# Two-layer forward pass with attention, state-space mixing and feed-forward stages

A Trainium2 kernel in Tile, and a series of changes to it. Each change is traced through the code, then its result is given.

The kernel streams each weight matrix from HBM in chunks and splits it into F32R high and low parts, so that several matmuls into PSUM give close to fp32 products. A list of units runs in order; each unit's `evac` drains PSUM on ScalarE or VectorE and may append generator jobs to `fg`, which is stepped only at its head, while `bg` and `slow` hold background work. Jobs publish their products in `P.XT`, and `need` steps the queues until a missing key appears. Row norms come from `rstd`, an integer seed followed by three Newton iterations. Dependencies recorded per tile access supply the semaphores between engines and the release of tile slots.

## The inputs

The reference program's inputs, by name, type and shape:

~~~text
x: float32 [1, 256, 2048]
p: float32 [1, 1, 256, 256]
g_mix_pre: float32 [1, 2048]
w_in: float32 [1, 2048, 10240]
w_branch_a: float32 [1, 512, 2048]
w_branch_b: float32 [1, 512, 2048]
w_out: float32 [1, 2048, 2048]
g_mix_post: float32 [1, 2048]
g_ffn_pre: float32 [1, 2048]
w_up: float32 [1, 2048, 11264]
conv_w: float32 [1, 3, 11264]
conv_b: float32 [1, 11264]
w_down: float32 [1, 5632, 2048]
g_ffn_post: float32 [1, 2048]
w_ple_in: float32 [1, 256, 2048]
w_ple_gate: float32 [1, 2048, 2048]
attn_norm_g_2: float32 [1, 2048]
w_in_2: float32 [1, 2048, 5888]
b_in_2: float32 [1, 5888]
attn_sinks_2: float32 [1, 16]
ssm_a_re_2: float32 [1, 32, 64]
ssm_a_im_2: float32 [1, 32, 64]
ssm_log_dt_2: float32 [1, 32]
ssm_b_re_2: float32 [1, 32, 64, 16]
ssm_b_im_2: float32 [1, 32, 64, 16]
ssm_c_re_2: float32 [1, 32, 16, 64]
ssm_c_im_2: float32 [1, 32, 16, 64]
ssm_d_2: float32 [1, 512]
w_glu_2: float32 [1, 512, 1024]
b_glu_2: float32 [1, 1024]
w_branch_attn_2: float32 [1, 1024, 2048]
w_branch_ssm_2: float32 [1, 512, 2048]
w_out_2: float32 [1, 2048, 2048]
ffn_norm_g_2: float32 [1, 2048]
w_up_2: float32 [1, 2048, 11264]
conv_w_2: float32 [1, 3, 5632]
conv_b_2: float32 [1, 5632]
w_down_2: float32 [1, 5632, 2048]
final_norm_g_2: float32 [2048]
~~~

## The kernel

This version passes the check below. Parts that the changes do not touch are left out, as marked.

~~~python
import math
from collections import deque
from contextlib import ExitStack
import numpy as np
import concourse.bass as bass
import concourse.tile as tile
from concourse import mybir
F32 = mybir.dt.float32
F32R = mybir.dt.float32r
BF16 = mybir.dt.bfloat16
I32 = mybir.dt.int32
AF = mybir.ActivationFunctionType
OP = mybir.AluOpType
AX = mybir.AxisListType
PSUM = bass.MemoryType.PSUM
D = 2048
DFF = 5632
EPS = 1e-6
BIG = 3e32
NB = DFF // 512
RAW_BUFS = 4
HL_BUFS = 4
LEAD = 3
T4_BUFS = 25
SLOW_BUDGET = 1.7
DEBT = 4.0
WARM = (4, 2, 3)
FIRST_SIZES = [1, 1, 2, 2, 2, 2, 2, 2, 2]
X_PIECES = {3: [2], 4: [3], 5: [4], 6: [5], 7: [6], 8: [7]}
BG_AT_ONCE = 2
def shape_constants():
    i = np.arange(128)
    d = (i[:, None] - i[None, :]).astype(np.float64)
    blocks = []
    for dil in (1, 4, 16):
        diag = np.where((d >= 0) & (d % dil == 0), d, BIG)
        off = d + 128
        off = np.where((off % dil == 0) & ((off <= 128) if dil == 1 else True), off, BIG)
        blocks += [off, diag]
    tri = (i[:, None] >= i[None, :]).astype(np.float64)
    ones = np.ones((128, 128))
    before = np.where(i[:, None] < i[None, :], 0.0, -1e30)
    neg = np.concatenate([before, np.zeros((128, 128)), before], 1)
    diag2 = np.where(d >= 0, d, BIG)
    off2 = np.where(d < 0, d + 128, BIG)
    par = np.zeros((128, 128))
    par[:, 0] = (i // 16) % 2 == 0
    par[:, 1] = (i // 16) % 2 == 1
    return np.concatenate(blocks + [tri, ones, neg, off2, diag2, np.eye(128), par], 1).astype(np.float32)
# ... lines 50 to 52 left out
def operand(x):
    return x[:, 0], x[:, 1], x
class Unit:
    def __init__(self, chunks, n, evac, pre=None, turned=False, mid=None, tail=0):
        self.mid, self.tail, self.kept = mid, tail, []
        self.chunks, self.n, self.evac, self.pre, self.turned = chunks, n, evac, pre, turned
        self.kh = 1024 // n if turned else 2
        self.banks = n // 128 if turned else 2
# ... lines 61 to 78 left out
    def products(self, nc, ps, ops, hi, lo, first, end, order):
        nk, n = len(ops), self.n
        if self.turned:
            for k, t in order:
                s = slice(t * 128, t * 128 + 128)
                nc.tensor.matmul(ps[t], hi[:, k, s], ops[k][2], start=first and k == 0, stop=False)
            for k, t in order:
                s = slice(t * 128, t * 128 + 128)
                nc.tensor.matmul(ps[t][:, 0:256], lo[:, k, s], ops[k][0], start=False, stop=end and k == nk - 1)
            return
        for k, t in order:
            xh, xl, _ = ops[k]
            s = slice(t * 128, t * 128 + 128)
            start, stop = first and k == 0, end and k == nk - 1
            o = ps[t][:, :n]
            nc.tensor.matmul(o, xl[:, s], hi[:, k, :n], start=start, stop=False)
            nc.tensor.matmul(o, xh[:, s], hi[:, k, :n], start=False, stop=False)
            nc.tensor.matmul(o, xh[:, s], lo[:, k, :n], start=False, stop=stop)
class Prog:
    def __init__(self, tc, ctx, ins, out, tap=None):
        self.tc, self.nc, self.ins, self.out = tc, tc.nc, ins, out
        self.tap = tap or (lambda *a: None)
        pool = lambda name, bufs=1, **k: ctx.enter_context(tc.tile_pool(name=name, bufs=bufs, **k))
# ... lines 102 to 121 left out
    def name(self, s):
        self.n += 1
        return f"{s}_{self.n}"
    def t4(self, shape, dt=F32, name="t"):
        return self.p_t4.tile(shape, dt, name=self.name(name), tag="t4")
    def b16(self, shape, name="b"):
        return self.p_b16.tile(shape, F32, name=self.name(name), tag="b16")
    def sm(self, shape, name="s", dt=F32, bufs=4):
        return self.p_sm.tile(shape, dt, name=self.name(name), tag=f"sm{name}", bufs=bufs)
    def const(self, shape, name, dt=F32):
        return self.p_c.tile(shape, dt, name=name)
    def tp(self, shape):
        return self.p_tp.tile(shape, F32, name=self.name("tp"), tag="tp")
    def ms(self, shape):
        return self.p_ms.tile(shape, F32, name=self.name("ms"), tag="ms")
    def advance(self, q):
        while q:
            try:
                next(q[0])
                return
            except StopIteration:
                q.popleft()
    def job(self, gen):
        self.fg.append(gen)
        self.born[gen] = self.hs
    def charge(self, cost):
        self.budget -= cost
    def stage(self, q, job):
        try:
            self.charge(next(job) or 0)
        except StopIteration:
            q.remove(job)
# ... lines 154 to 169 left out
    def need(self, key):
        while key not in self.XT:
            if self.fg:
                self.advance(self.fg)
            else:
                assert self.bg or self.slow, f"nothing makes {key}"
                self.advance(self.bg or self.slow)
        return self.XT[key]
    def ahead(self, keys):
        moved = False
        for k in keys[self.hs:self.hs + 2]:
            if any(x not in self.XT for x in k):
                self.advance(self.fg)
                moved = True
        return moved
    def wait(self, *keys):
        while any(k not in self.XT for k in keys):
            yield
    def drain(self, q):
        while q:
            self.advance(q)
    def unit(self, w, k0, nk, n0, n, xt, evac, pre=None, sizes=None, turned=False, mid=None, tail=0):
        chunks, c = [], 0
        sizes = list(sizes or [])
        while c < nk:
            m = sizes.pop(0) if sizes else min(2048 // n if turned else 4, nk - c)
            chunks.append((w, k0 + c * 128, m, n0, n, [(xt, c + a) if isinstance(xt, str) else xt[c + a] for a in range(m)]))
            c += m
        self.items.append(Unit(chunks, n, evac, pre, turned, mid, tail))
    def call(self, fn):
        self.items.append(fn)
    def run(self, setup):
# ... lines 202 to 208 left out
        def dma(upto):
            while st["dma"] < min(upto, len(chunks)):
# ... lines 211 to 216 left out
                raw = self.p_raw.tile(shape, F32, name=f"raw{i}", tag="raw")
# ... lines 218 to 220 left out
        def split(upto):
            while st["half"] < min(upto, len(halves)):
# ... lines 223 to 227 left out
                hi = self.p_hl.tile([128, kh, 1024 // kh], F32R, name=f"hi{s}", tag="hi")
                lo = self.p_hl.tile([128, kh, 1024 // kh], F32R, name=f"lo{s}", tag="lo")
# ... lines 230 to 237 left out
        for u in self.items:
# ... lines 239 to 244 left out
            for i, c in enumerate(u.chunks):
                _, _, m, _, n, xt = c
                for h in range(0, m, u.kh):
                    ops = [self.need(x) for x in xt[h:h + u.kh]]
                    split(self.hs + 1)
                    if ps is None:
                        ps = [self.p_acc.tile([128, 512], F32, name=self.name("acc"), tag="acc")
# ... lines 252 to 266 left out
    def transpose(self, out, in_):
        n = in_.shape[0]
        self.nc.tensor.transpose(out, in_, self.ident[:n, :n])
    def cols(self, specs, ahead=2, wait=3):
        nc = self.nc
        pend = deque()
        for spec in list(specs) + [None] * ahead:
            if spec is not None:
                rows, dst = spec
                r = self.p_row.tile([128, 128], F32, name=self.name("rows"), tag="rows", bufs=3)
                src = rows if isinstance(rows, bass.AP) else rows[0]
                out = r[:src.shape[0]] if isinstance(rows, bass.AP) else rows[1](r)
                nc.gpsimd.dma_start(out, src)
                pend.append((r, dst))
            if len(pend) > ahead or (spec is None and pend):
# ... lines 282 to 288 left out
    def row_bcast(self, vec):
        r = self.p_row.tile([128, 512], F32, name=self.name("gb"), tag="gb")
        n = vec.shape[-1]
        self.nc.gpsimd.dma_start(r[:, :n], bass.AP(tensor=vec.tensor, offset=vec.offset, ap=[[0, 128], [1, n]]))
        return r
    def split_to(self, dst, src):
        hi, lo = dst
        self.nc.scalar.activation(hi, src, AF.Copy)
        self.nc.vector.tensor_tensor(lo, src, hi.bitcast(F32), op=OP.subtract)
    def xt_job(self, name, kt0, X, gain=None, nk=4):
        nc = self.nc
        for a0 in range(0, nk, 2):
# ... lines 301 to 309 left out
                for a in range(m):
                    k = kt0 + a0 + a
                    nc.scalar.activation(xt[:, a, 0], ps[:, a], AF.Copy, scale=gain[:, k:k + 1])
                for a in range(m):
                    k = kt0 + a0 + a
                    nc.vector.scalar_tensor_tensor(xt[:, a, 1], ps[:, a], gain[:, k:k + 1], xt[:, a, 0].bitcast(F32),
                                                   op0=OP.mult, op1=OP.subtract)
            for a in range(m):
                self.XT[name, kt0 + a0 + a] = operand(xt[:, a])
            yield
    def rstd_begin(self, ss):
        v = self.sm([128, 2], "v")
        self.nc.vector.tensor_reduce(v, ss[:, :, 0:3], axis=AX.X, op=OP.add)
        self.nc.vector.tensor_scalar(v, v, 0.5 / D, 0.5 * EPS, op0=OP.mult, op1=OP.add)
        return v
    def rstd(self, ss, v, name, urgent=True, cols=(0, 1)):
        nc = self.nc
        e = nc.vector if urgent else nc.gpsimd
        if len(cols) == 1:
            ss, v = ss[:, cols[0]:cols[0] + 1], v[:, cols[0]:cols[0] + 1]
        n = len(cols)
        nc.vector.scalar_tensor_tensor(v, ss[:, :, 3], 0.5 / D, v, op0=OP.mult, op1=OP.add)
        y = self.sm([128, n], "y", I32)
        e.tensor_scalar(y, v.bitcast(I32), -0.5, float(0x5F3759DF - (1 << 22) - (1 << 31)), op0=OP.mult, op1=OP.add)
        y = y.bitcast(F32)
        out = self.const([128, n], name)
        for it in range(3):
            t = self.sm([128, n], "nt")
            y2 = out if it == 2 else self.sm([128, n], "ny")
            if urgent:
                for c in [slice(c, c + 1) for c in range(n)]:
                    e.scalar_tensor_tensor(t[:, c], y[:, c], v[:, c], y[:, c], op0=OP.mult, op1=OP.mult)
                for c in [slice(c, c + 1) for c in range(n)]:
                    e.scalar_tensor_tensor(y2[:, c], t[:, c], -1.5, y[:, c], op0=OP.add, op1=OP.mult)
            else:
                e.tensor_tensor(t, y, y, op=OP.mult)
                e.tensor_tensor(t, t, v, op=OP.mult)
                e.tensor_scalar(t, t, -1.5, None, op0=OP.add)
                e.tensor_tensor(y2, t, y, op=OP.mult)
            y = y2
        return out
    def square(self, ss, t, j, x):
        junk = self.p_row.tile([128, 512], BF16, name=self.name("junk"), tag="junk", bufs=1)
        self.nc.scalar.activation(junk[:, :x.shape[-1]], x, AF.Square, accum_out=ss[:, t, j:j + 1])
    def rows(self, r):
        p = self.tp([128, 2, 128])
        for t in range(2):
            self.transpose(p[:, t], r[:, t:t + 1].to_broadcast([128, 128]))
        o = self.p_row.tile([128, 2, 128], F32, name=self.name("R"), tag="gb")
        self.nc.scalar.activation(o, p, AF.Copy)
        return o.rearrange("p t n -> p (t n)")[:, None, :].to_broadcast([128, 2, 256])
    def sum_parts(self, o, ps):
        for a in range(2):
            self.nc.scalar.activation(o[:, a], ps[a][:, 256:512], AF.Copy)
        for a in range(2):
            self.nc.vector.tensor_tensor(o[:, a], o[:, a], ps[a][:, 0:256], op=OP.add)
    def evac_scaled(self, ps, rstd, name):
        o = self.t4([128, 2, 512], name=name)
        for t in range(2):
            self.nc.scalar.activation(o[:, t, :], ps[t], AF.Copy, scale=rstd[:, t:t + 1])
        return o
def first_block(P):
    nc, I = P.nc, P.ins
    w_in = I["w_in"][0]
    S = {}
    C = I["shape_consts"]
    tok = lambda ap: ap.rearrange("(t p) n -> p t n", p=128)
    def setup():
# ... lines 378 to 383 left out
        r = P.p_row.tile([128, 128], F32, name=P.name("rows"), tag="rows", bufs=3)
# ... lines 385 to 387 left out
        def warm_up(n):
            p = P.ms([128, 512])
            for _ in range(n):
                nc.tensor.matmul(p, warm[:, 0, :128], warm[:, 1], start=True, stop=True)
        warm_up(WARM[0])
        S["ss0"] = P.const([128, 2, 4], "ss0")
        P.g_mix = P.const([128, 16], "g_mix")
        p = P.tp([128, 16])
# ... lines 396 to 399 left out
        def before_first():
            P.advance(P.fg)
            warm_up(WARM[2])
        P.items.insert(0, before_first)
    def load_x(dst, n0, n, e=nc.sync):
        e.dma_start(dst[:, :, n0:n0 + n], tok(I["x"][0])[:, :, n0:n0 + n])
    def x_piece(i):
        for j in X_PIECES[i]:
            load_x(S["x"], 256 * j, 256)
    P.pre_dma = {i: (lambda i=i: x_piece(i)) for i in X_PIECES}
    def x_job():
        for j in range(4):
            xj = S["x"][:, :, j * 512:(j + 1) * 512]
            if j == 0:
                for a in range(2):
                    for _ in P.xt_job("u", a, xj[:, :, a * 128:(a + 1) * 128], P.g_mix, nk=1):
                        pass
                yield
                yield from P.xt_job("u", 2, xj[:, :, 256:512], P.g_mix, nk=2)
            else:
                yield from P.xt_job("u", 4 * j, xj, P.g_mix)
        for j in range(4):
            for t in range(2):
                P.square(S["ss0"], t, j, S["x"][:, t, j * 512:(j + 1) * 512])
            yield
        r = P.XT["rstd"] = P.rstd(S["ss0"], P.rstd_begin(S["ss0"]), "rstd0", urgent=False)
        P.XT["rstdq"] = P.const([128, 2], "rstdq")
        nc.vector.tensor_scalar(P.XT["rstdq"], r, 1.0 / math.sqrt(128.0), None, op0=OP.mult)
        yield
        S["cB"] = P.t4([128, 640], name="cB")
        nc.sync.dma_start(S["cB"], C[:, C_TRI:C_TRI + 640])
        S["cA"] = P.t4([128, 768], name="cA")
        nc.sync.dma_start(S["cA"], C[:, C_DIST:C_DIST + 768])
        P.slow.append(columns())
        yield
    def columns():
        rows = lambda ap: ap.rearrange("o (r c) -> (o r) c", c=128)
        P.g_ffn = P.const([128, 16], "g_ffn")
        P.cw1 = P.const([128, 4, 88], "cw1")
        cw = I["conv_w"][0].rearrange("w (r c) -> w r c", c=128)
        specs = [(rows(I["g_ffn_pre"]), P.g_ffn)] + [(cw[w], P.cw1[:, w]) for w in range(3)]
        specs.append((rows(I["conv_b"]), P.cw1[:, 3]))
        yield from P.cols(specs + second_columns(P))
        nc.vector.tensor_scalar(P.bq, P.bq, 0.125, None, op0=OP.mult)
    def alloc_heads(key, how):
        def go():
            S[key] = how()
        return go
    def rows(q):
        if ("R", q) not in S:
            S["R", q] = P.rows(P.need("rstdq" if q else "rstd"))
        return S["R", q]
    def qk(key, n0, q, sizes=None):
        def evac(ps, i):
            o = S[key][:, 2 * i:2 * i + 2]
            P.sum_parts(o, ps)
            def job():
                if ("R", q) not in S:
                    yield
                    yield
                nc.vector.tensor_tensor(o, o, rows(q), op=OP.mult)
                if i:
                    P.XT[key] = True
                yield
            P.job(job())
        def both(ps):
            for i in range(2):
                evac(ps[2 * i:2 * i + 2], i)
        if sizes:
            P.unit(w_in, 0, 16, n0, 512, "u", both, sizes=sizes, turned=True)
        else:
            for i in range(2):
                P.unit(w_in, 0, 16, n0 + 256 * i, 256, "u", lambda ps, i=i: evac(ps, i), turned=True)
    def vv(key, n0):
        def evac(ps):
            for t in range(2):
                nc.scalar.activation(S[key][:, t], ps[t], AF.Copy, scale=P.need("rstd")[:, t:t + 1])
            P.XT[key] = True
        P.unit(w_in, 0, 16, n0, 512, "u", evac)
    def heads4(name):
        return P.t4([128, 4, 256], name=name)
    def stick(h):
# ... lines 482 to 487 left out
        z = P.ms([128, 384])
        nc.tensor.matmul(z[:, 0:256], k[:, h, 0:128], q[:, h, :], start=True, stop=True)
        nc.tensor.matmul(z[:, 256:384], k[:, h, 128:256], q[:, h, 128:256], start=True, stop=True)
        buf = P.t4([128, 2, 384], name="stick")
        zm, sp = buf[:, 0], buf[:, 1]
# ... lines 493 to 499 left out
        r = P.ms([128, 384])
        nc.tensor.matmul(r[:, 0:128], tri, sp[:, 0:128], start=True, stop=True)
        nc.tensor.matmul(r[:, 128:256], tri, sp[:, 128:256], start=True, stop=False)
        nc.tensor.matmul(r[:, 128:256], ones, sp[:, 256:384], start=False, stop=True)
        nc.tensor.matmul(r[:, 256:384], tri, sp[:, 256:384], start=True, stop=True)
        nc.vector.tensor_tensor(zm, zm, r, op=OP.subtract)
        nc.scalar.activation(zm, zm, AF.Exp)
# ... lines 507 to 510 left out
        o = P.ms([128, 256])
        hs = slice(h * 128, (h + 1) * 128)
        nc.tensor.matmul(o[:, 0:128], v[:, 0, hs], zm[:, 0:128], start=True, stop=True)
        nc.tensor.matmul(o[:, 128:256], v[:, 0, hs], zm[:, 128:256], start=True, stop=False)
        nc.tensor.matmul(o[:, 128:256], v[:, 1, hs], zm[:, 256:384], start=False, stop=True)
        P.split_to((yb[:, h % 2, 0], yb[:, h % 2, 1]), o)
        P.XT["yb", h] = operand(yb[:, h % 2])
        yield
    def start_stick():
        P.bg.extend(stick(h) for h in range(4))
    def dilated(s, qt):
# ... lines 522 to 524 left out
        sc = P.t4([128, n], name="sc")
        qs = slice(qt * 128, (qt + 1) * 128)
        parts = [(0, 1, 2)] if qt == 0 else [(0, 1), (2,)]
        for part in parts:
            p = P.ms([128, len(part), nk * 128])
            for i, g in enumerate(part):
                nc.tensor.matmul(p[:, i], S[f"qa{g}"][:, s, qs], S[f"ka{g}"][:, s, 0:nk * 128], start=True, stop=True)
            for i, g in enumerate(part):
                c0 = g * 256
# ... lines 534 to 574 left out
    def alloc_A():
        big = [P.b16([128, 4, 1024], "qkv") for _ in range(2)]
        for i, key in enumerate(A_keys):
            buf = big[i // 4][:, i % 4] if i < 8 else P.t4([128, 1024], name=key)
            S[key] = buf.rearrange("p (h t) -> p h t", h=2 if key[0] == "v" else 4)
# ... lines 580 to 586 left out
    def gate_unit(c, j):
        def evac(ps):
            gates[c, j] = P.evac_scaled(ps, P.need("rstd"), "g" + c)
        P.unit(w_in, 0, 16, 6144 + (2048 if c == "b" else 0) + 512 * j, 512, "u", evac)
    def branch(c, j):
        def pre():
            g = gates[c, j]
            nc.scalar.activation(g, g, AF.Sigmoid)
        def evac(ps):
            g = gates[c, j]
            for t in range(2):
                nc.vector.tensor_tensor(g[:, t], g[:, t], ps[t], op=OP.mult)
            if c == "b":
                ga = gates.pop(("a", j))
                nc.vector.tensor_tensor(ga, ga, g, op=OP.add)
                gates.pop(("b", j))
                P.job(P.xt_job("mix", 4 * j, ga))
# ... lines 604 to 614 left out
    def start_out():
        S["ss1"] = P.const([128, 2, 4], "ss1")
        S["ss2"] = P.const([128, 2, 4], "ss2")
        P.h = P.b16([128, 2, D], "h")
        for j in range(4):
            load_x(P.h, 512 * j, 512)
        pe = P.t4([128, 2, 256], name="p")
        nc.gpsimd.dma_start(pe, tok(I["p"][0, 0]))
        P.job(P.xt_job("p", 0, pe, nk=2))
    def out_unit(j):
        def pre():
            S["gb", j] = P.row_bcast(I["g_mix_post"][0, 512 * j:512 * (j + 1)])
        def evac(ps):
# ... lines 628 to 633 left out
            if j == 2:
                S["v1"] = P.rstd_begin(S["ss1"])
            if j == 3:
                S["rstd1"] = P.rstd(S["ss1"], S["v1"], "rstd1")
                P.job(norm_job(gb))
                P.advance(P.fg)
# ... lines 640 to 642 left out
        P.unit(I["w_out"][0], 0, 16, 512 * j, 512, "mix", evac, pre)
    def normed(name, rstd, fs, gb, gain):
        def add(i):
            if i < 8:
                f, c = fs(i // 2), slice(256 * (i % 2), 256 * (i % 2) + 256)
                for t in range(2):
                    if i >= 6:
                        nc.vector.tensor_tensor(f[:, t, c], f[:, t, c], gb[:, c], op=OP.mult)
                    hi = P.h[:, t, 256 * i:256 * i + 256]
                    nc.vector.scalar_tensor_tensor(hi, f[:, t, c], rstd[:, t:t + 1], hi, op0=OP.mult, op1=OP.add)
        add(0)
        add(1)
        yield
        yield
        for j in range(4):
            for i, _ in enumerate(P.xt_job(name, 4 * j, P.h[:, :, j * 512:(j + 1) * 512], gain)):
                add(2 * j + i + 2)
                if i == 1 and gain is not None:
                    for t in range(2):
                        P.square(S["ss2"], t, j, P.h[:, t, j * 512:(j + 1) * 512])
                yield
    def norm_job(gb):
        yield from normed("h", S["rstd1"], lambda j: fgs[j], gb, P.g_ffn)
        fgs.clear()
        P.XT["rstd_f"] = P.rstd(S["ss2"], P.rstd_begin(S["ss2"]), "rstd2", urgent=False)
        yield
    P.e = {}
    def e_unit(j):
        def evac(ps):
            P.e[j] = P.t4([128, 2, 512], name="e")
            for t in range(2):
                nc.scalar.activation(P.e[j][:, t], ps[t], AF.Copy)
            P.charge(9)
        P.unit(I["w_ple_in"][0], 0, 2, 512 * j, 512, "p", evac, mid=(lambda ps: P.advance(P.fg)) if j % 2 else None)
    P.call(start_out)
    for j in range(4):
        out_unit(j)
    for j in range(2):
        e_unit(j)
    def start_ffn():
        S["f"] = P.b16([128, 2, D], "f")
    def down(ps, j, first, last):
# ... lines 685 to 692 left out
        if last:
            gb = S.pop(("gb", j))
            if j == 2:
                S["v3"] = P.rstd_begin(S["ss3"])
            if j == 3:
                S["rstd3"] = P.rstd(S["ss3"], S["v3"], "rstd3")
                P.job(normed("h2", S["rstd3"], lambda j: S["f"][:, :, 512 * j:512 * (j + 1)], gb, None))
                P.advance(P.fg)
# ... lines 701 to 704 left out
    P.call(lambda: S.__setitem__("ss3", P.const([128, 2, 4], "ss3")))
    ffn(P, I["w_up"][0], I["w_down"][0], "h", lambda: P.need("rstd_f"), lambda: P.cw1, AF.Gelu_apprx_tanh, True, down,
        lambda j: S.__setitem__(("gb", j), P.row_bcast(I["g_ffn_post"][0, 512 * j:512 * (j + 1)])),
        lambda: P.slow.append(P.ssm_params()))
    for j in range(2, 4):
        e_unit(j)
    P.ss_x2 = None
    def ple_unit(j):
        def evac(ps):
            if P.ss_x2 is None:
                P.ss_x2 = P.const([128, 2, 4], "ss4")
            g = P.t4([128, 2, 512], name="ple")
            hj = P.h[:, :, j * 512:(j + 1) * 512]
            e = P.e.pop(j)
            for t in range(2):
                nc.scalar.activation(g[:, t], ps[t], AF.Sigmoid)
                nc.vector.tensor_tensor(g[:, t], g[:, t], e[:, t], op=OP.mult)
                nc.vector.tensor_tensor(hj[:, t], hj[:, t], g[:, t], op=OP.add)
            def job():
                yield from P.xt_job("x2", 4 * j, hj, P.g_attn)
                for t in range(2):
                    P.square(P.ss_x2, t, j, hj[:, t])
                if j == 3:
                    P.XT["rstd_x2"] = P.rstd(P.ss_x2, P.rstd_begin(P.ss_x2), "rstd4", urgent=False)
                yield
            P.job(job())
        P.unit(I["w_ple_gate"][0], 0, 16, 512 * j, 512, "h2", evac)
    for j in range(4):
        ple_unit(j)
def ffn(P, w_up, w_down, xt, rstd, cw, gelu, conv_value, down, last_pre, before_last=None, last_how={}):
    nc = P.nc
    R = {}
    def rows():
        if not R:
            R[0] = P.rows(rstd())
        return R[0]
    def conv(src, dst, f):
        c = cw()
        for a in range(2):
            nc.scalar.activation(dst[:, a], src[:, a], AF.Identity, scale=c[:, 2, f + a:f + a + 1],
                                 bias=c[:, 3, f + a:f + a + 1])
        for a in range(2):
            for w, sh in ((1, 1), (0, 2)):
                nc.vector.scalar_tensor_tensor(dst[:, a, sh:], src[:, a, :256 - sh], c[:, w, f + a:f + a + 1],
                                               dst[:, a, sh:], op0=OP.mult, op1=OP.add)
    def features(ps):
        o = P.t4([128, 2, 2, 256], name="up")
        P.sum_parts(o[:, 0], ps)
        return o
    G = {}
    def gate_evac(b):
        def evac(ps):
            o = features(ps)
            def job():
                src, dst = o[:, 0], o[:, 1]
                if not R:
                    yield
                    yield
                nc.vector.tensor_tensor(src, src, rows(), op=OP.mult)
                conv(src, dst, 2 * b)
                yield
                nc.scalar.activation(dst, dst, gelu)
                G[b] = dst
            P.job(job())
        return evac
    def value_evac(b):
        def evac(ps):
            o = features(ps)
            def job():
                g = G.pop(b)
                v = o[:, 0]
                nc.vector.tensor_tensor(v, v, rows(), op=OP.mult)
                if conv_value:
                    conv(v, o[:, 1], 44 + 2 * b)
                    v = o[:, 1]
                    yield
                nc.vector.tensor_tensor(g, g, v, op=OP.mult)
                t = P.t4([128, 2, 2, 256], F32R, "gt")
                P.split_to((t[:, :, 0], t[:, :, 1]), g)
                for a in range(2):
                    P.XT[xt + "g", 2 * b + a] = operand(t[:, a])
                yield
            P.job(job())
        return evac
    def ups(b):
        cols = (0, DFF) if conv_value else (DFF, 0)
        if b == 0:
            P.unit(w_up, 0, 16, cols[0], 512, xt, lambda ps: [gate_evac(i)(ps[2 * i:2 * i + 2]) for i in range(2)], turned=True)
        for i in (2 * b, 2 * b + 1):
            if b:
                P.unit(w_up, 0, 16, cols[0] + 256 * i, 256, xt, gate_evac(i), turned=True)
            P.unit(w_up, 0, 16, cols[1] + 256 * i, 256, xt, value_evac(i), turned=True)
    def downs(b0, b1):
        for j in range(4):
            P.unit(w_down, b0 * 512, 4 * (b1 - b0), 512 * j, 512,
                   [(xt + "g", 4 * b0 + k) for k in range(4 * (b1 - b0))],
                   lambda ps, j=j: down(ps, j, b0 == 0, b1 == NB),
                   (lambda j=j: last_pre(j)) if b1 == NB else None,
                   **(last_how if b1 == NB and j == 3 else {}))
# ... lines 804 to 839 left out
def second_block(P):
    nc, I = P.nc, P.ins
    w_in, b_in = I["w_in_2"][0], I["b_in_2"][0]
    S = {}
    C = I["shape_consts"]
    rstd = lambda: P.need("rstd_x2")
    def ssm_params():
        w = P.t4([128, 64, 16], name="ssmw")
        n_used = [0]
        def col():
            n_used[0] += 1
            return w[:, n_used[0] - 1]
# ... lines 852 to 855 left out
        r2 = P.sm([128, 2], "ldt")
        nc.gpsimd.dma_start(r2[:16], I["ssm_log_dt_2"][0].rearrange("(s q) -> s q", q=2))
        par = P.sm([128, 2], "par")
        nc.gpsimd.dma_start(par, C[:, C_PAR:C_PAR + 2])
        L = P.t4([128, 1024], name="Lbc")
        Lb = L[:, 0:512].rearrange("p (i s h) -> p i s h", i=2, s=16)
        Lc = L[:, 512:1024].rearrange("p (i k e) -> p i k e", i=2, k=4)
        for i, c in enumerate(("ssm_b_re_2", "ssm_b_im_2")):
            nc.gpsimd.dma_start(Lb[:, i], I[c][0].rearrange("g p h -> (g p) h").rearrange("(s r) h -> r s h", r=128))
        for i, c in enumerate(("ssm_c_re_2", "ssm_c_im_2")):
            nc.gpsimd.dma_start(Lc[:, i], I[c][0].rearrange("g h p -> (g h) p").rearrange("(k r) p -> r k p", r=128))
        yield from P.cols([(two(I["ssm_a_re_2"]), a_re), (two(I["ssm_a_im_2"]), a_im)])
        r = P.p_row.tile([128, 128], F32, name=P.name("rows"), tag="rows", bufs=3)
        nc.gpsimd.tensor_copy(r[:16].rearrange("s (q p) -> s q p", q=2), r2[:16, :, None].to_broadcast([16, 2, 64]))
        yield
        yield
# ... lines 872 to 895 left out
        PW = S["PW"] = tab[:, 0:512].rearrange("p (r i j) -> p r i j", r=2, i=16)
        AR = S["AR"] = tab[:, 512:832].rearrange("p (c l h r i) -> p c l h r i", c=2, l=5, h=2, r=2)
# ... lines 898 to 913 left out
        tt(zi, zi, t, OP.subtract)
        tt(zi, zi, den, OP.mult)
        yield
        zb = lambda z: z[:, :, None].to_broadcast([128, 16, 16])
        BP = P.t4([128, 2, 16, 32], name="BP")
        nc.gpsimd.memset(BP, 0.0)
        m = P.t4([128, 4, 16, 16], name="bm")
        yield
        for n, (i, z) in enumerate(((0, zr), (1, zi), (1, zr), (0, zi))):
            tt(m[:, n], Lb[:, i], zb(z), OP.mult)
            yield
        for q in range(2):
            ps = slice(64 * q, 64 * q + 64)
            for ri, op in ((0, OP.subtract), (1, OP.add)):
                tt(BP[ps, ri, :, 16 * q:16 * q + 16], m[ps, 2 * ri], m[ps, 2 * ri + 1], op)
                yield
        yield
        BT = S["BT"] = P.t4([128, 2, 4, 128], name="BT")
        for ri in range(2):
            p = P.ms([128, 512])
            for kt in range(4):
                P.transpose(p[:, kt * 128:(kt + 1) * 128], BP[:, ri, 4 * kt:4 * kt + 4, :].rearrange("p s h -> p (s h)"))
            nc.scalar.activation(BT[:, ri], p, AF.Copy)
            yield
        CP = P.t4([128, 2, 4, 2, 64], name="CP")
        for ri in range(2):
            for q in range(2):
                ts(CP[:, ri, :, q], Lc[:, ri], par[:, q:q + 1], 1.0 - 2.0 * ri, OP.mult, OP.mult)
        CT = S["CT"] = P.t4([128, 2, 4, 128], name="CT")
        yield
        yield
# ... lines 945 to 950 left out
        def cmul(o, a, b, tmp):
            (orr, oi), (xr, xi), (yr, yi) = o, a, b
            tt(tmp[0], xr, yr, OP.mult)
            tt(tmp[1], xi, yi, OP.mult)
            tt(tmp[2], xr, yi, OP.mult)
            tt(tmp[3], xi, yr, OP.mult)
            tt(orr, tmp[0], tmp[1], OP.subtract)
            tt(oi, tmp[2], tmp[3], OP.add)
# ... lines 959 to 964 left out
        for lev in range(5):
            src = (PW[:, 0, :, 0], PW[:, 1, :, 0]) if lev == 0 else cur
            for hf in range(2):
                s8 = slice(8 * hf, 8 * hf + 8)
                for ri in range(2):
                    nc.gpsimd.tensor_copy(AR[:, 0, lev, hf, ri], src[0][:, s8])
                    ts(AR[:, 1, lev, hf, ri], src[1][:, s8], 1.0 - 2.0 * ri, None, OP.mult)
            if 1 <= lev < 4:
# ... lines 973 to 975 left out
            yield
        P.XT["ssm"] = True
        yield
    P.ssm_params = ssm_params
    def ssm():
# ... lines 981 to 983 left out
        X = P.b16([128, 2, 8, 16, 16], "xs")
        def inputs(hf, i0):
            ps = [P.tp([128, 2, 256]) for _ in range(2)]
            for ri in range(2):
                for a in range(2):
                    kt, sub = 2 * hf + (i0 + a) // 4, (i0 + a) % 4
                    rows = slice(32 * sub, 32 * sub + 32)
                    nc.tensor.matmul(ps[a][:, ri], BT[rows, ri, kt], uT[rows, kt], start=True, stop=True)
            for a in range(2):
                nc.scalar.activation(X[:, :, i0 + a].rearrange("p r j b -> p r (j b)"), ps[a], AF.Copy)
        def outputs(hf, q):
            kt = 2 * hf + q
            p = P.tp([128, 256])
            for sub in range(4):
                o = p[32 * sub:32 * sub + 32]
                for ri in range(2):
                    nc.tensor.matmul(o, CT[:, ri, kt, 32 * sub:32 * sub + 32],
                                     X[:, ri, 4 * q + sub].rearrange("p j b -> p (j b)"), start=ri == 0, stop=ri == 1)
            nc.vector.scalar_tensor_tensor(uT[:, kt], uT[:, kt], P.dskip[:, kt:kt + 1], p, op0=OP.mult, op1=OP.add)
        def level(hf, lev, src, dst):
            n = src.shape[-1]
            A = [AR[:, c, lev, hf, :, :, None].to_broadcast([128, 2, 8, n]) for c in range(2)]
            v = [z[:, :16 * n].rearrange("p (r i b) -> p r i b", r=2, i=8) for z in (m, m2)]
            tt(v[0], A[0], src, OP.mult)
            tt(v[1], A[1], src, OP.mult)
            yield 0.5
            tt(dst, dst, v[0], OP.add)
            for ri in range(2):
                tt(dst[:, ri], dst[:, ri], v[1][:, 1 - ri], OP.add)
            yield 0.6
# ... lines 1014 to 1061 left out
        yield
    def features(ps, key, dst, scale, bias, by_step=False):
        tk = P.evac_scaled(ps, rstd(), "tk")
        def job():
            for a0 in (0, 2):
                pt = P.tp([128, 2, 256])
                for a in range(2):
                    for t in range(2):
                        P.transpose(pt[:, a, t * 128:(t + 1) * 128], tk[:, t, (a0 + a) * 128:(a0 + a + 1) * 128])
                for a in range(2):
                    k = a0 + a
                    o, i = dst()[:, k], pt[:, a]
                    if by_step:
                        o, i = o.rearrange("p (j b) -> p b j", j=16), i.rearrange("p (b j) -> p b j", b=16)
                    nc.scalar.activation(o, i, AF.Identity, scale=scale, bias=bias(k))
                yield
            P.XT[key] = True
        P.job(job())
    def proj(n0, n, evac, pre=None):
        P.unit(w_in, 0, 16, n0, n, "x2", evac, pre)
    def alloc(key, shape):
        def go():
            S[key] = P.t4(shape, name=key)
        P.call(go)
# ... lines 1086 to 1096 left out
        def job():
            pt = P.tp([128, 2, 256])
            for g in range(2):
                for t in range(2):
                    P.transpose(pt[:, g, t * 128:(t + 1) * 128], tk[:, t, g].rearrange("p d e -> p (d e)"))
            for g in range(2):
                nc.scalar.activation(S["kd"][:, g], pt[:, g], AF.Identity, bias=P.bk[:, g:g + 1])
            P.XT["kd"] = True
            yield
        P.job(job())
    def alloc_kv():
        t = P.t4([128, 1024], name="kv")
        S["v"] = t[:, 256:512]
        S["kd"] = t[:, 512:1024].rearrange("p (a n) -> p a n", a=2)
        S["d2"] = t[:, 0:256]
        nc.gpsimd.dma_start(S["d2"], C[:, C_D2:C_D2 + 256])
# ... lines 1113 to 1185 left out
    def gate_unit(c, j):
        n0 = {"a": 1792, "s": 3840}[c] + 512 * j
        def pre():
            S["gb", c, j] = P.row_bcast(b_in[n0:n0 + 512])
        def evac(ps):
            gb = S.pop(("gb", c, j))
            o = gates[c, j] = P.t4([128, 2, 512], name="g" + c)
            for t in range(2):
                nc.vector.scalar_tensor_tensor(o[:, t], ps[t], rstd()[:, t:t + 1], gb, op0=OP.mult, op1=OP.add)
            P.charge(1.3)
        proj(n0, 512, evac, pre)
    def branch(c, j):
        def pre():
            g = gates[c, j]
            nc.scalar.activation(g, g, AF.Sigmoid)
        def evac(ps):
            g = gates[c, j]
            for t in range(2):
                nc.vector.tensor_tensor(g[:, t], g[:, t], ps[t], op=OP.mult)
            if c == "s":
                ga = gates.pop(("a", j))
                nc.vector.tensor_tensor(ga, ga, g, op=OP.add)
                gates.pop((c, j))
                P.job(P.xt_job("mg", 4 * j, ga))
# ... lines 1210 to 1212 left out
        def evac(ps):
            gb = S["bglu"][:, 512 * i:512 * i + 512]
            o = P.t4([128, 2, 512], name="glu")
            for t in range(2):
                nc.vector.tensor_tensor(o[:, t], ps[t], gb, op=OP.add)
            if i == 0:
                S["glu"] = o
            else:
                nc.scalar.activation(o, o, AF.Sigmoid)
                nc.vector.tensor_tensor(S["glu"], S["glu"], o, op=OP.mult)
                P.job(P.xt_job("sg", 0, S.pop("glu")))
        P.unit(I["w_glu_2"][0], 0, 4, 512 * i, 512, "ys", evac)
    def load_bglu():
        S["bglu"] = P.t4([128, 1024], name="bglu")
        v = I["b_glu_2"][0]
        nc.gpsimd.dma_start(S["bglu"], bass.AP(tensor=v.tensor, offset=v.offset, ap=[[0, 128], [1, 1024]]))
    for c in "as":
        for j in range(4):
# ... lines 1231 to 1237 left out
    for j in range(4):
        branch("s", j)
    S["ss"] = None
    def out_unit(j):
        def evac(ps):
            if S["ss"] is None:
                S["ss"] = P.const([128, 2, 4], "ss5")
            hj = P.h[:, :, j * 512:(j + 1) * 512]
            for t in range(2):
                nc.vector.tensor_tensor(hj[:, t], hj[:, t], ps[t], op=OP.add)
            def job():
                yield from P.xt_job("hx", 4 * j, hj, P.g_ffn2)
                for t in range(2):
                    P.square(S["ss"], t, j, hj[:, t])
                if j == 3:
                    P.XT["rstd_hx"] = P.rstd(S["ss"], P.rstd_begin(S["ss"]), "rstd5", urgent=False)
                yield
            P.job(job())
        P.unit(I["w_out_2"][0], 0, 16, 512 * j, 512, "mg", evac)
    for j in range(4):
        out_unit(j)
    def down(ps, j, first, last):
        hj = P.h[:, :, j * 512:(j + 1) * 512]
        if first and j == 0:
            S["ss6"] = P.const([128, 2, 4], "ss6")
        if last and j == 3:
            final(ps, 1)
            return
        for t in range(2):
            nc.vector.tensor_tensor(hj[:, t], hj[:, t], ps[t], op=OP.add)
            if last:
                P.square(S["ss6"], t, j, hj[:, t])
        if last:
            gb = S.pop(("gb", "final", j))
            if j == 2:
                S["v6"] = P.rstd_begin(S["ss6"])
            for t in range(2):
                nc.vector.tensor_tensor(hj[:, t], hj[:, t], gb, op=OP.mult)
    def final(ps, t):
        h = P.h[:, t]
        nc.vector.tensor_tensor(h[:, 1536:], h[:, 1536:], ps[t], op=OP.add)
        P.square(S["ss6"], t, 3, h[:, 1536:])
        r = P.rstd(S["ss6"], S["v6"], f"rstd6{t}", cols=(t,))
        for j in (0, 1, 3, 2):
            hj = h[:, j * 512:(j + 1) * 512]
# ... lines 1283 to 1288 left out
            nc.sync.dma_start(P.out[0, t * 128:(t + 1) * 128, j * 512:(j + 1) * 512], hj)
    ffn(P, I["w_up_2"][0], I["w_down_2"][0], "hx", lambda: P.need("rstd_hx"), lambda: P.cw2, AF.Gelu, False, down,
        lambda j: S.__setitem__(("gb", "final", j), P.row_bcast(I["final_norm_g_2"][512 * j:512 * (j + 1)])),
        last_how=dict(mid=lambda ps: final(ps, 0), tail=4))
def two_pi_parts():
    rest, parts = 2 * math.pi, []
    for bits in (11, 11, 11):
        e = math.floor(math.log2(rest))
        q = 2.0 ** (e - bits + 1)
        p = math.floor(rest / q) * q
        parts.append(p)
        rest -= p
    return parts + [float(np.float32(rest))]
_INS = ['x', 'p', 'g_mix_pre', 'w_in', 'w_branch_a', 'w_branch_b', 'w_out', 'g_mix_post', 'g_ffn_pre', 'w_up',
        'conv_w', 'conv_b', 'w_down', 'g_ffn_post', 'w_ple_in', 'w_ple_gate', 'attn_norm_g_2', 'w_in_2', 'b_in_2',
# ... lines 1304 to 1306 left out
def body(tc, ins, out):
    with ExitStack() as ctx:
        P = Prog(tc, ctx, ins, out)
        ctx.enter_context(tc.manual_schedule())
        first_block(P)
        second_block(P)
        P.run(P.setup)
def kernel(**inputs):
    import concourse.bacc as _bacc
    from concourse.bass_utils import run_bass_kernel_spmd as _run
    nc = _bacc.Bacc("TRN2", target_bir_lowering=False, num_devices=1)
    arrays, ins = {}, {}
    data = {name: np.ascontiguousarray(inputs[name]) for name in _INS}
    data["shape_consts"] = shape_constants()
    for name, a in data.items():
        arrays[f"in_{name}_dram"] = a
        ins[name] = nc.dram_tensor(f"in_{name}_dram", a.shape, mybir.dt.from_np(a.dtype), kind="ExternalInput").ap()
    out = nc.dram_tensor("out_0_dram", (1, 256, D), F32, kind="ExternalOutput").ap()
# ... lines 1325 to 1329 left out
~~~

## The check

Each version is built for the chip and then run in the instruction-level simulator with its race detector on. The run must end, and the outputs must be finite and agree with the reference within bounds. A version can fail by a data race (a PSUM bank conflict among them), a semaphore race, a deadlock, NaN or inf, wrong values, a read of memory that it has not written, or a refusal by the build. The simulator fills memory that was never written with NaN and refuses most reads of bytes that still belong to an earlier tile. Tile gives a tile its slot at its first write; tiles of one tag take their slots in the order in which the code first writes them, while other ready work may be reordered; a deadlock over slots is found when the kernel is built.

## Change 1, to the kernel above

~~~diff
--- before.py
+++ after.py
@@ -422,7 +422,7 @@
             for t in range(2):
                 P.square(S["ss0"], t, j, S["x"][:, t, j * 512:(j + 1) * 512])
             yield
-        r = P.XT["rstd"] = P.rstd(S["ss0"], P.rstd_begin(S["ss0"]), "rstd0", urgent=False)
+        r = P.XT["rstd"] = P.rstd(S["ss0"], P.rstd_begin(S["ss0"]), "rstd0")
         P.XT["rstdq"] = P.const([128, 2], "rstdq")
         nc.vector.tensor_scalar(P.XT["rstdq"], r, 1.0 / math.sqrt(128.0), None, op0=OP.mult)
         yield
@@ -454,9 +454,6 @@
             o = S[key][:, 2 * i:2 * i + 2]
             P.sum_parts(o, ps)
             def job():
-                if ("R", q) not in S:
-                    yield
-                    yield
                 nc.vector.tensor_tensor(o, o, rows(q), op=OP.mult)
                 if i:
                     P.XT[key] = True
~~~

The change computes `rstd0` with the column-wise `nc.vector` branch of `rstd` instead of the `nc.gpsimd` branch, and removes the two yields before the first `rows(q)` in the `qk` job. Two things are to be checked: whether `"rstd"` and `"rstdq"` are in `P.XT` before any `qk` job calls `rows(q)`, and whether the vector branch leaves the same signed value in `rstd0`.

`x_job` sets `P.XT["rstd"]` and `P.XT["rstdq"]` with no yield between them. It also makes the "u" operands, for which `before_first`, item 0, steps `P.fg` ahead of every unit. A `qk` unit reads 16 such operands before its `evac` runs, and only then does `P.job(job())` append the job. `advance` steps `q[0]` alone and pops it only at `StopIteration`, so the job first runs after `x_job` has ended. The removed yields kept the job at the head and let no other `fg` generator run. Both keys are present, and the loop in `need` is not entered.

For v = 0.5 the integer seed has bits near 0xBF7759DF, about -0.966. The vector loop forms `t` as y·v·y and `y2` as (t - 1.5)·y, for both column slices; the gpsimd loop forms the same expression in four instructions. The factor t - 1.5 is near -1, so the sign runs minus, plus, minus, plus. `out` takes the third result, positive as the gpsimd branch leaves it.

Verdict: it passes the check.

Result: the version passed the check.

## Change 2, to the kernel above

~~~diff
--- before.py
+++ after.py
@@ -757,9 +757,6 @@
             o = features(ps)
             def job():
                 src, dst = o[:, 0], o[:, 1]
-                if not R:
-                    yield
-                    yield
                 nc.vector.tensor_tensor(src, src, rows(), op=OP.mult)
                 conv(src, dst, 2 * b)
                 yield
@@ -1250,7 +1247,7 @@
                 for t in range(2):
                     P.square(S["ss"], t, j, hj[:, t])
                 if j == 3:
-                    P.XT["rstd_hx"] = P.rstd(S["ss"], P.rstd_begin(S["ss"]), "rstd5", urgent=False)
+                    P.XT["rstd_hx"] = P.rstd(S["ss"], P.rstd_begin(S["ss"]), "rstd5")
                 yield
             P.job(job())
         P.unit(I["w_out_2"][0], 0, 16, 512 * j, 512, "mg", evac)
~~~

The change removes the two yields before the first `rows()` in the `ffn` gate job and computes `rstd5` on `nc.vector`. Two things are to be checked: whether the vector branch of `rstd` leaves the positive inverse root in `rstd5`, and whether `"rstd_f"` and `"rstd_hx"` are in `P.XT` when a gate job calls `rows()`, so `need` never advances the running generator.

With `urgent` left at True, `e` is `nc.vector`. The seed adds `0x5F3759DF - (1 << 22) - (1 << 31)` to minus half the bits of v, and the last term sets the sign bit: for 2v = 1 the seed is about -0.966. Each iteration computes (y·v·y - 1.5)·y, a factor of about -1. The values run 0.998, -1.000, 1.000 in each column, and the third goes to `out`. `rstd5` is the positive inverse root.

`norm_job` makes the "h" operands and then sets "rstd_f". The jobs of the second block's `out_unit` make "hx", and the one with `j == 3` sets "rstd_hx". All entered `fg` through `P.job`. The first unit of `ups` reads 16 of these operands before `gate_evac` appends its job, and `advance` steps only `q[0]` until that generator ends. The publishing job has therefore left the queue when the gate job starts. The removed yields held the head and ran nothing else in `fg`. `need` finds the key and never reaches `self.advance`.

Verdict: it passes the check.

Result: the version passed the check.

## Change 3, on top of change 2

~~~diff
--- before.py
+++ after.py
@@ -322,31 +322,20 @@
         self.nc.vector.tensor_reduce(v, ss[:, :, 0:3], axis=AX.X, op=OP.add)
         self.nc.vector.tensor_scalar(v, v, 0.5 / D, 0.5 * EPS, op0=OP.mult, op1=OP.add)
         return v
-    def rstd(self, ss, v, name, urgent=True, cols=(0, 1)):
+    def rstd(self, ss, v, name, cols=(0, 1)):
         nc = self.nc
-        e = nc.vector if urgent else nc.gpsimd
         if len(cols) == 1:
             ss, v = ss[:, cols[0]:cols[0] + 1], v[:, cols[0]:cols[0] + 1]
         n = len(cols)
         nc.vector.scalar_tensor_tensor(v, ss[:, :, 3], 0.5 / D, v, op0=OP.mult, op1=OP.add)
-        y = self.sm([128, n], "y", I32)
-        e.tensor_scalar(y, v.bitcast(I32), -0.5, float(0x5F3759DF - (1 << 22) - (1 << 31)), op0=OP.mult, op1=OP.add)
-        y = y.bitcast(F32)
+        y = self.sm([128, n], "y")
+        nc.vector.tensor_scalar(y, v, 2.0, 1.0, op0=OP.mult, op1=OP.add)
+        t = self.sm([128, n], "nt")
         out = self.const([128, n], name)
-        for it in range(3):
-            t = self.sm([128, n], "nt")
-            y2 = out if it == 2 else self.sm([128, n], "ny")
-            if urgent:
-                for c in [slice(c, c + 1) for c in range(n)]:
-                    e.scalar_tensor_tensor(t[:, c], y[:, c], v[:, c], y[:, c], op0=OP.mult, op1=OP.mult)
-                for c in [slice(c, c + 1) for c in range(n)]:
-                    e.scalar_tensor_tensor(y2[:, c], t[:, c], -1.5, y[:, c], op0=OP.add, op1=OP.mult)
-            else:
-                e.tensor_tensor(t, y, y, op=OP.mult)
-                e.tensor_tensor(t, t, v, op=OP.mult)
-                e.tensor_scalar(t, t, -1.5, None, op0=OP.add)
-                e.tensor_tensor(y2, t, y, op=OP.mult)
-            y = y2
+        for c in [slice(c, c + 1) for c in range(n)]:
+            nc.vector.scalar_tensor_tensor(t[:, c], y[:, c], v[:, c], y[:, c], op0=OP.mult, op1=OP.mult)
+        nc.vector.tensor_scalar(t, t, -1.0, 1.5, op0=OP.mult, op1=OP.add)
+        nc.vector.tensor_tensor(out, t, y, op=OP.mult)
         return out
     def square(self, ss, t, j, x):
         junk = self.p_row.tile([128, 512], BF16, name=self.name("junk"), tag="junk", bufs=1)
@@ -422,7 +411,7 @@
             for t in range(2):
                 P.square(S["ss0"], t, j, S["x"][:, t, j * 512:(j + 1) * 512])
             yield
-        r = P.XT["rstd"] = P.rstd(S["ss0"], P.rstd_begin(S["ss0"]), "rstd0", urgent=False)
+        r = P.XT["rstd"] = P.rstd(S["ss0"], P.rstd_begin(S["ss0"]), "rstd0")
         P.XT["rstdq"] = P.const([128, 2], "rstdq")
         nc.vector.tensor_scalar(P.XT["rstdq"], r, 1.0 / math.sqrt(128.0), None, op0=OP.mult)
         yield
@@ -454,9 +443,6 @@
             o = S[key][:, 2 * i:2 * i + 2]
             P.sum_parts(o, ps)
             def job():
-                if ("R", q) not in S:
-                    yield
-                    yield
                 nc.vector.tensor_tensor(o, o, rows(q), op=OP.mult)
                 if i:
                     P.XT[key] = True
@@ -664,7 +650,7 @@
     def norm_job(gb):
         yield from normed("h", S["rstd1"], lambda j: fgs[j], gb, P.g_ffn)
         fgs.clear()
-        P.XT["rstd_f"] = P.rstd(S["ss2"], P.rstd_begin(S["ss2"]), "rstd2", urgent=False)
+        P.XT["rstd_f"] = P.rstd(S["ss2"], P.rstd_begin(S["ss2"]), "rstd2")
         yield
     P.e = {}
     def e_unit(j):
@@ -725,7 +711,7 @@
                 for t in range(2):
                     P.square(P.ss_x2, t, j, hj[:, t])
                 if j == 3:
-                    P.XT["rstd_x2"] = P.rstd(P.ss_x2, P.rstd_begin(P.ss_x2), "rstd4", urgent=False)
+                    P.XT["rstd_x2"] = P.rstd(P.ss_x2, P.rstd_begin(P.ss_x2), "rstd4")
                 yield
             P.job(job())
         P.unit(I["w_ple_gate"][0], 0, 16, 512 * j, 512, "h2", evac)
~~~

The change makes `rstd` use a linear first guess and one Newton step, always on `nc.vector`, and drops the two yields in the `qk` job. Two things are to be checked: whether `out` agrees with `1/sqrt(2v)` within bounds for every `v` the callers produce, and whether `"rstd"` and `"rstdq"` are in `P.XT` when a `qk` job calls `rows(q)`.

With s = 2v the new code gives y = 1 + s and `out` = (1.5 - s·y²/2)·y. This agrees with 1/√s only near s = 0.47; it is -1 at s = 1 and grows as -s⁴/2. Take a row of `P.h` with s = 2, a unit x plus a unit branch. `rstd2` becomes (1.5 - 9)·3 = -22.5 in place of 0.71, 32 times too large. `value_evac` multiplies gate by value, both scaled by it, so an f of unit size becomes about 10³ and its mean square 10⁶. `rstd3` is then about -5e23, still finite, and `add` puts f·rstd3, about 5e26, into `P.h`.

`ple_unit` next runs `P.square(P.ss_x2, t, j, hj[:, t])`, an `AF.Square` over a [128, 512] slice of `P.h`. Magnitudes above 1.8e19 square past the fp32 limit of 3.4e38, so this activation yields infinities.

The `qk` place holds: `x_job` leaves `fg` before a `qk` job reaches its head. The wrong sign at s = 1 is the same fault, visible only when finished outputs are compared.

Verdict: it produces NaN or inf.

Result: the version produced NaN or inf.

~~~text
NonfiniteError: dt.float32@h_247_4215_set:[[4096, 128], [1, 512]]_acted has 27995 nonfinite elements, 42.71697998046875%
~~~
